# A change to a kernel

A Trainium2 kernel in raw Bass. Each change is traced through the code before it is run; then its result is given, and at the end why.

## The inputs

From the reference program:

~~~python
D_MODEL = 2048
BATCH = 1
SEQ = 256
DEPTH = 1
DEC_BATCH = 8
DEC_SEQ = 1
PAST_LEN = 2048
PAGE_SIZE = 128
A_HEADS = 12
A_HD = 64
A_W = A_HEADS * A_HD
BRANCHES = ((128, 1), (512, 4), (2048, 16))
MAX_WIN = max(w for w, _ in BRANCHES)
A_SCALE = A_HD ** -0.5
NUM_BUCKETS = 32
MAX_DISTANCE = MAX_WIN
POOL_WINDOWS = (2, 4, 8, 16)
POOL_G = len(POOL_WINDOWS)
POOL_W = D_MODEL - A_W
POOL_C = POOL_W // POOL_G
POOL_HIST = max(POOL_WINDOWS) - 1
IN_W = 3 * A_W + POOL_W
N_MEM = 256
X_HEADS = 4
X_HD = 128
X_W = X_HEADS * X_HD
X_SCALE = X_HD ** -0.5
N_GROUPS = 4
E_PER_GROUP = 8
N_EXPERTS = N_GROUPS * E_PER_GROUP
TOP_K = 2
D_EXPERT = 512
MOE_BLOCK = 128
EPS = 1e-6
kernel_name = "hymba_dilated_pool_hmoe_step"
~~~

The reference program's inputs, by name, type and shape:

~~~text
x_prompt: float32 [1, 256, 2048]
x_sample: float32 [8, 1, 2048]
cache_win_k: float32 [1, 8, 2048, 12, 64]
cache_win_v: float32 [1, 8, 2048, 12, 64]
state_pool: float32 [1, 8, 15, 1280]
cache_mem_k: float32 [1, 8, 256, 4, 128]
cache_mem_v: float32 [1, 8, 256, 4, 128]
mem_prompt: float32 [1, 256, 2048]
rel_bias: float32 [32, 12]
norm_mix_g: float32 [1, 2048]
w_in: float32 [1, 2048, 3584]
q_norm_g: float32 [1, 64]
k_norm_g: float32 [1, 64]
pool_w: float32 [1, 4, 320, 320]
pool_scale: float32 [1, 1280]
w_out: float32 [1, 2048, 2048]
norm_cross_g: float32 [1, 2048]
norm_mem_g: float32 [1, 2048]
w_cq: float32 [1, 2048, 512]
w_ck: float32 [1, 2048, 512]
w_cv: float32 [1, 2048, 512]
cq_norm_g: float32 [1, 128]
ck_norm_g: float32 [1, 128]
w_co: float32 [1, 512, 2048]
norm_ffn_g: float32 [1, 2048]
w_rg: float32 [1, 2048, 4]
b_rg: float32 [1, 4]
w_re: float32 [1, 2048, 32]
b_re: float32 [1, 32]
w_e_gate: float32 [1, 32, 2048, 512]
w_e_up: float32 [1, 32, 2048, 512]
w_e_down: float32 [1, 32, 512, 2048]
~~~

## The kernel

This version passes the check below. Parts that the changes do not touch are left out, as marked.

~~~python
from contextlib import ExitStack
import math
import numpy as np
import concourse.bass as bass
from concourse import mybir
F32 = mybir.dt.float32
I32 = mybir.dt.int32
U32 = mybir.dt.uint32
ALU = mybir.AluOpType
ACT = mybir.ActivationFunctionType
AX = mybir.AxisListType
P = 128
D = 2048
KT = D // P
SEQ = 256
PT = SEQ // P
NB = 8
TOK = SEQ + NB
H, HD = 12, 64
AW = H * HD
POOL_WINDOWS = (2, 4, 8, 16)
PG, PC = 4, 320
PW = PG * PC
HIST = 15
IN_W = 3 * AW + PW
NCH = IN_W // 512
WB = 2048
NM = 256
XH, XD = 4, 128
XW = XH * XD
NG, EG = 4, 8
NE = NG * EG
# ... lines 33 to 35 left out
BLK = 32
OVB = 2 * TOK // BLK
NBLK = NE + OVB
NBUCKET, MAXD = 32, 2048
# ... lines 40 to 50 left out
        mult = sum(1 for w, s in BRANCHES if 0 <= d <= w and d % s == 0)
# ... lines 52 to 59 left out
NDEC = sum(DEC_ROWS)
DEC_DIST = ([P - r for r in range(P)] + [512 - 4 * r for r in range(96)] + [0] + [2048 - 16 * r for r in range(96)])
VG = 3
# ... lines 63 to 70 left out
NCORR = sum(n for _, _, n in CORR)
CONST_W = dict(ident=P, tri=P, moe=NE + NE + 3 + OVB + BLK, corr=NCORR, pools=PG * NB, flip=P, hmask=VC, sel=VG * NB,
               ohp=384, ohs=NDEC)
# ... lines 74 to 79 left out
def constants():
# ... lines 81 to 94 left out
    for g, lo, n in CORR:
        part("corr")[:, lo:lo + n] = POOL_WINDOWS[g] / (1.0 + np.arange(n))
    ps = part("pools").reshape(P, PG, NB)
    for g, w in enumerate(POOL_WINDOWS):
        for b in range(NB):
            ps[b * HIST + HIST - (w - 1):b * HIST + HIST, g, b] = 1.0 / w
    for g in range(VG):
        for b in range(NB):
            for hh in range(4):
                part("hmask")[32 * g + 4 * b + hh, HD * hh:HD * hh + HD] = 1.0
                part("sel")[32 * g + 4 * b + hh, NB * g + b] = 1.0
# ... lines 106 to 115 stand in the diff
           + ["kT"] * KT + ["rsum"] + ["qsum"] * 4 + ["xturn"] * 2 + ["xval", "xsturn", "xturn", "xval", "xsvals", "xturn", "xval",
                                                              "xsturned", "xval"])
def nth(order, name, j=0):
    return [i for i, x in enumerate(order) if x == name][j] + 1
def hybrid_decoder_layer(nc, a):
    with ExitStack() as ctx:
        def sem(name):
            return ctx.enter_context(nc.semaphore(name))
# ... lines 124 to 127 left out
        ring = sb("ring", [P, 3, 8192])
        xT = sb("xT", [P, KT, TOK])
        hreg = sb("hreg", [P, KT * TOK])
        Z = sb("Z", [P, 12576])
        qkm = sb("qkm", [P, 4096])
        ident = sb("ident", [P, P])
        tri = sb("tri", [P, P])
# ... lines 135 to 137 left out
        moec = sb("moec", [P, 2 * NE + 3 + OVB + BLK])
        poolsc = sb("poolsc", [P, PG, NB])
        corr = sb("corr", [P, NCORR])
        sel = sb("sel", [P, VG * NB])
        gT = sb("gT", [P, NGAIN])
        gE = sb("gE", [P, KT])
        gqk = sb("gqk", [P, 2, HD])
        gck = sb("gck", [P, 1, XD])
        st = sb("st", [P, 160])
        rbc = sb("rbc", [P, TOK])
        wr = sb("wr", [P, KT, 36])
        b36 = sb("b36", [P, 36])
# ... lines 150 to 157 left out
        dg = Z[:, 10368:10752].rearrange("p (t n) -> p t n", t=3)
        hmT = slot2[:, 0:KT * NM].rearrange("p (k t) -> p k t", k=KT)
        rb = psm[:, 0, 0:H]
        rbs = psm[:, 0, 16:144].rearrange("p (i h) -> p i h", i=4)
        bias = slot2[:, 4608:4608 + H * SEQ].rearrange("p (h j) -> p h j", h=H)
        bias_flat = slot2[:, 4608:4608 + H * SEQ]
        biasS = slot2[:, 7680:7680 + NDEC]
        flip = slot2[:, 8192 - P:8192]
        hankel = qkm[:, 0:H * SEQ]
        ohp = qkm[:, 0:384]
        ohs = qkm[:, 384:384 + NDEC]
# ... lines 169 to 172 left out
        mk = Z[:, 10752:11776].rearrange("p (t n) -> p t n", t=2)
# ... lines 174 to 195 left out
        CK, CV, IN0 = 0, 1, 2
        POOLW = IN0 + NCH
        WOUT = POOLW + 1
        CQ, CO = WOUT + 4, WOUT + 5
# ... lines 200 to 243 left out
        first_landed, const_landed = sem("first_landed"), sem("const_landed")
        x_landed = [sem(f"x_landed{i}") for i in range(3)]
        mem_landed = [sem("mem_landed0"), sem("mem_landed1")]
        w_landed = [sem("w_landed0"), sem("w_landed1")]
        v_filled, v_freed = sem("v_filled"), sem("v_freed")
        a_filled, a_freed = sem("a_filled"), sem("a_freed")
        dve_seq = sem("dve_seq")
        squared, mean_ready, root_ready = sem("squared"), sem("mean_ready"), sem("root_ready")
        scales_ready, diag_ready = sem("scales_ready"), sem("diag_ready")
        h_ready = sem("h_ready")
        zeros_ready, pads_ready = sem("zeros_ready"), sem("pads_ready")
# ... lines 255 to 261 stand in the diff
        val_landed = [sem(f"val_landed{i}") for i in range(3)]
        keys_used, vals_used = sem("keys_used"), sem("vals_used")
        s_biased, s_exped, s_probs = sem("s_biased"), sem("s_exped"), sem("s_probs")
        pvals_zero = sem("pvals_zero")
# ... lines 266 to 283 left out
        gu_landed, gu_used = [sem("gu_landed0"), sem("gu_landed1")], [sem("gu_used0"), sem("gu_used1")]
# ... lines 285 to 291 left out
        def cc(name, p=P):
            lo, hi = CONST_AT[name]
            return cdr[0:p, lo:hi]
        def wk(i):
            return ring[:, i % 2, :].rearrange("p (k n) -> p k n", k=KT)
        def piece_landed(eng, i):
            eng.wait_ge(w_landed[i % 2], 16 * (i // 2 + 1))
        def v_at(name, j=0):
            return nth(V_ORDER, name, j)
        def a_at(name, j=0):
            return nth(A_ORDER, name, j)
        N_FIRST, N_CONST = 7, 18
        SQ_OUT, SQ_CQ, SQ_CO = 10, 10 + KT, 14 + KT
        def piece_used(eng, i):
            if i in (CK, CV):
                eng.wait_ge(v_filled, v_at(("ck", "cv")[i]))
            elif i < IN0 + 4:
                eng.wait_ge(v_filled, v_at("in", i - IN0))
            elif i < POOLW:
                eng.wait_ge(a_filled, a_at("u", 4 * (i - IN0 - 4) + 1))
            elif i == POOLW:
                eng.wait_ge(a_filled, a_at("map", UT - 1))
            elif i < CQ:
                eng.wait_ge(v_filled, v_at("out", 4 * (i - WOUT) + 3))
            elif i == CQ:
                eng.wait_ge(v_filled, v_at("cq", 3))
# ... lines 318 to 325 left out
        def _(sp):
            def big(i):
                if i >= 2:
                    piece_used(sp, i - 2)
                dst = wk(i)
                if IN0 <= i < POOLW:
                    n = i - IN0
                    src = a["w_in"][0][:, 512 * n:512 * n + 512].rearrange("(k p) n -> p k n", p=P)
                elif i == POOLW:
                    dst, src = pw, a["pool_w"][0].rearrange("g c d -> (g c) d").rearrange("(k p) d -> p k d", p=P)
                elif WOUT <= i < CQ:
                    n = i - WOUT
                    src = a["w_out"][0][:, 512 * n:512 * n + 512].rearrange("(k p) n -> p k n", p=P)
                else:
                    src = a[{CK: "w_ck", CV: "w_cv", CQ: "w_cq", CO: "w_co"}[i]][0].rearrange("(k p) n -> p k n", p=P)
                    if i == CO:
                        dst = ring[:, i % 2, :].rearrange("p (k n) -> p k n", k=XH)
                sp.dma_start(dst, src).then_inc(w_landed[i % 2], 16)
            sp.dma_start(ident[:], cc("ident")).then_inc(first_landed, 16)
            for i, g in enumerate(("norm_mix_g", "norm_mem_g", "norm_cross_g", "norm_ffn_g")):
                sp.dma_start(grow[KT * i:KT * i + KT], a[g][0].rearrange("(k p) -> k p", p=P)).then_inc(first_landed, 16)
            sp.dma_start(grow[4 * KT:4 * KT + UT], a["pool_scale"][0].rearrange("(k p) -> k p", p=P)).then_inc(first_landed, 16)
# ... lines 348 to 369 stand in the diff
            sp.dma_start(b36[:, NG:36], a["b_re"].to_broadcast([P, NE])).then_inc(router_landed, 16)
            sp.wait_ge(v_freed, v_at("bias", 0))
            sp.dma_start(bias_dram[:, :], brow[0:H, :]).then_inc(brow_stored, 16)
            sp.wait_ge(brow_stored, 16)
            sp.wait_ge(v_freed, v_at("bias", 1))
            sp.dma_start(hankel.rearrange("p (h j) -> p h j", h=H),
                         bass.AP(tensor=bias_dram.tensor, offset=0, ap=[[1, P], [384, H], [1, SEQ]]))\
                .then_inc(bias_landed, 16)
            big(IN0)
            big(IN0 + 1)
            sp.wait_ge(mk_normed, 3)
            sp.dma_start(a["mem_k_prompt"][0, 0].rearrange("(t p) h e -> p t (h e)", p=P), mk).then_inc(mem_stored, 16)
# ... lines 382 to 392 left out
            sp.wait_ge(a_freed, a_at("sin", 4))
            sp.wait_ge(v_freed, v_at("in", 4))
            for dst, src in ((a["win_v_prompt"][0, 0].rearrange("(t p) h e -> p t (h e)", p=P), z[:, 0:2, 2 * AW:3 * AW]),
                             (a["win_v_sample"][0, :, WB - 1].rearrange("b h e -> b (h e)"), z[0:NB, 2, 2 * AW:3 * AW])):
                sp.dma_start(dst, src).then_inc(rows_stored, 16)
            big(IN0 + 6)
            big(POOLW)
            sp.dma_start(state[0:NB * HIST, :], a["state_pool"][0].rearrange("b s n -> (b s) n")).then_inc(state_landed, 16)
            sp.wait_ge(v_filled, v_at("score", 11))
            sp.dma_start(hmask, cc("hmask")).then_inc(hmask_landed, 16)
            big(WOUT)
            sp.wait_ge(a_freed, a_at("uout", 3))
            for lo, n, r in ((0, AW, 32), (AW, PW - AW, 64)):
                rows = z[r:r + 32, 2, 2 * AW:2 * AW + n]
                sp.dma_start(a["pool_prompt"][0, 0, :, lo:lo + n], rows[32 - NB - HIST:32 - NB]).then_inc(rows_stored, 16)
                sp.dma_start(a["pool_sample"][0, :, HIST - 1, lo:lo + n], rows[32 - NB:32]).then_inc(rows_stored, 16)
            for i in range(WOUT + 1, CO + 1):
                big(i)
            def gate_up(i, e, half):
                for m in range(2):
                    w = a[("w_e_gate", "w_e_up")[m]][0]
                    src = w[e] if isinstance(i, int) else w[bass.ds(e, 1)].rearrange("o k n -> (o k) n")
                    sp.dma_start(ring[:, half, 4096 * m:4096 * m + 4096].rearrange("p (k n) -> p k n", k=8),
                                 src.rearrange("(p k) n -> p k n", k=KT)[:, 8 * half:8 * half + 8, :])\
                        .then_inc(gu_landed[half], 16)
            def down(i, e):
                src = a["w_e_down"][0][e] if isinstance(i, int) else a["w_e_down"][0][bass.ds(e, 1)].rearrange("o k n -> (o k) n")
# ... lines 420 to 430 left out
            sp.wait_ge(v_filled, v_at("xsscore"))
            down(0, 0)
            sp.wait_ge(a_filled, a_at("xval", 3))
# ... lines 434 to 447 left out
            for t in range(3):
                sp.wait_ge(x_final, t + 1)
                if t < 2:
                    sp.dma_start(a["y_prompt"][0, t * P:(t + 1) * P, :], x3[:, t, :]).then_inc(stored, 16)
# ... lines 452 to 469 stand in the diff
                pool.dma_start(buf[0:96, 1], c[WB - 512:WB - P].rearrange("(r q) n -> r q n", q=4)[:, 0]).then_inc(landed, 16)
                pool.dma_start(buf[0:96, 2], c[0:1536].rearrange("(r q) n -> r q n", q=16)[:, 0]).then_inc(landed, 16)
                pool.dma_start(buf[96:97, 1], new).then_inc(landed, 16)
            def key_rows(b):
                if b >= 2:
                    pool.wait_ge(keys_used, b - 1)
                window_rows(0, b, kbuf[b % 2], key_landed[b % 2],
                            a["win_k_sample"][0, b, WB - 1:WB].rearrange("s h e -> s (h e)"))
                pool.dma_start(qrep[:, b % 2], qs_dram[b:b + 1, :].to_broadcast([P, AW])).then_inc(key_landed[b % 2], 16)
            def value_rows(b):
                if b >= 3:
                    pool.wait_ge(vals_used, b - 2)
                window_rows(1, b, vbuf[b % 3], val_landed[b % 3], z[b:b + 1, 2, 2 * AW:3 * AW])
# ... lines 483 to 505 stand in the diff
                value_rows(b)
            pool.wait_ge(v_filled, v_at("score", 11))
# ... lines 508 to 522 stand in the diff
                pool.wait_ge(a_filled, a_at("kT", 2 * b - 3))
# ... lines 524 to 543 stand in the diff
            mm = nc.tensor.matmul
            turn = nc.tensor.transpose
            def vbank(name):
                nonlocal nv
                if nv >= 4:
                    pe.wait_ge(v_freed, nv - 3)
                assert nv >= len(V_ORDER) or V_ORDER[nv] == name, (nv, name, V_ORDER[nv])
                nv += 1
                return VB[(nv - 1) % 4]
            def abank(name):
                nonlocal na
                if na >= 4:
                    pe.wait_ge(a_freed, na - 3)
                assert A_ORDER[na] == name, (na, name, A_ORDER[na])
                na += 1
                return AB[(na - 1) % 4]
            def all_emptied():
                pe.wait_ge(v_freed, nv)
                pe.wait_ge(a_freed, na)
            def project(xt, w, tile, bk, filled, n=512):
                for k in range(KT):
                    last = mm(bk[:, 0:n], xt[:, k, tile * P:tile * P + P], w[:, k, 0:n], start=(k == 0), stop=(k == KT - 1))
                last.then_inc(filled, 1)
            def project_sample(w, bk, n):
                for k in range(KT):
                    for c in range(4):
                        last = mm(bk[32 * c:32 * c + NB, 0:n], hT[:, k, SEQ:TOK], w[:, k, n * c:n * c + n],
                                  start=(k == 0), stop=(k == KT - 1))
                last.then_inc(a_filled, 1)
            pe.wait_ge(first_landed, 16 * N_FIRST)
            turn(vbank("gains")[:, 0:NGAIN], grow, ident[0:NGAIN, 0:NGAIN]).then_inc(v_filled, 1)
            for t in range(2):
                pe.wait_ge(mem_landed[t], 16)
            for j in range(8):
                bk = vbank("mem")
                for i in range(2):
# ... lines 580 to 585 stand in the diff
                bk = abank("x")
                for t in range(2):
                    turn(bk[:, P * t:P * t + P], xraw[:, t, P * k:P * k + P], ident[:])
                turn(bk[:, SEQ:TOK], xraw[0:NB, 2, P * k:P * k + P], ident[0:NB, 0:NB]).then_inc(a_filled, 1)
            pe.wait_ge(const_landed, 16 * N_CONST)
            pe.wait_ge(zeros_ready, 2)
            bk = vbank("bias")
            mm(bk[0:H, 0:384], rb[0:33], ohp[0:33, :], start=True, stop=True).then_inc(v_filled, 1)
            bk = vbank("bias")
            mm(bk[:, 0:NDEC], rbs[0:33].rearrange("p i h -> p (i h)"), ohs[0:33, :], start=True, stop=True)\
                .then_inc(v_filled, 1)
            pe.wait_ge(diag_ready, 1)
            bk = vbank("scale")
            for t in range(3):
# ... lines 600 to 609 stand in the diff
                for j in range(2):
                    for t in range(2):
                        last = turn(bk[:, P * (2 * j + t):P * (2 * j + t) + P],
                                    mk[:, t, P * (2 * pair + j):P * (2 * pair + j) + P], ident[:])
                last.then_inc(a_filled, 1)
            pe.wait_ge(h_ready, KT)
            for n in range(5):
                width = 512 if n < 4 else 256
                piece_landed(pe, IN0 + n)
# ... lines 619 to 621 left out
                if n == 1:
                    pe.wait_ge(bias_landed, 16)
                    for f in range(6):
                        mm(vbank("flip")[:, :], flip, hankel[:, 512 * f:512 * f + 512], start=True, stop=True)\
                            .then_inc(v_filled, 1)
            def channels(j):
# ... lines 628 to 634 left out
                last.then_inc(a_filled, 1)
            def channel_rows(first, end):
                pe.wait_ge(a_freed, a_at("u", end - 1))
# ... lines 638 to 640 left out
                last.then_inc(a_filled, 1)
            def turn_queries_keys():
                pe.wait_ge(qk_normed, 3)
                for s in range(2):
                    for pair in range(0, PAIRS, 2):
# ... lines 646 to 650 left out
                        last.then_inc(a_filled, 1)
            def score(p):
                if p == 0:
                    pe.wait_ge(a_freed, a_at("qk", 5))
                banks = [vbank("score"), vbank("score")]
                for lo, rows, n in ((0, slice(0, P), P), (P, slice(P, SEQ), SEQ)):
                    for i in range(2):
                        r = slice(64 * i, 64 * i + 64)
                        last = mm(banks[i][:, lo:lo + n], qkT[r, 0, p, rows], qkT[r, 1, p, 0:n], start=True, stop=True)
                        if lo:
                            last.then_inc(v_filled, 1)
            def turn_probs(p):
                pe.wait_ge(probs_ready, p + 1)
                for i in range(2):
# ... lines 665 to 667 left out
                    last.then_inc(a_filled, 1)
            def value(p):
                pe.wait_ge(a_freed, a_at("turn", 2 * p + 1))
# ... lines 671 to 675 left out
                last.then_inc(a_filled, 1)
# ... lines 677 to 705 left out
            for hf in range(2):
# ... lines 707 to 709 left out
                last.then_inc(v_filled, 1)
# ... lines 711 to 713 left out
            for hf in range(2):
# ... lines 715 to 718 left out
                last.then_inc(a_filled, 1)
# ... lines 720 to 730 left out
            last.then_inc(v_filled, 1)
            def pool_map(kt):
# ... lines 733 to 746 left out
                last.then_inc(a_filled, 1)
            pe.wait_ge(a_freed, a_at("sturn", 1))
            sv = vbank("svals")
            for b in range(NB):
# ... lines 751 to 755 left out
                last.then_inc(vals_used if b < NB - 1 else v_filled, 1)
# ... lines 757 to 759 left out
            pe.wait_ge(v_freed, v_at("svals"))
# ... lines 761 to 763 left out
            last.then_inc(a_filled, 1)
            for o in range(KT):
# ... lines 766 to 769 left out
                for i, k in enumerate([*range(PAIRS, KT), *range(PAIRS)]):
                    if o == 0 and k == PAIRS:
                        pe.wait_ge(a_freed, a_at("map", UT - 1))
                    if o == 0 and k == 0:
                        pe.wait_ge(a_freed, a_at("sel"))
                    last = mm(bk[:, 0:TOK], w[:, k, :], mix(k), start=(i == 0), stop=(i == KT - 1))
                last.then_inc(v_filled, 1)
# ... lines 777 to 782 left out
                last.then_inc(a_filled, 1)
            pe.wait_ge(acc_done, KT - 1)
            mm(abank("rsum")[:, 0:TOK], ones[:], acc, start=True, stop=True).then_inc(a_filled, 1)
            piece_landed(pe, CQ)
            def cross_query(h):
# ... lines 788 to 792 left out
                last.then_inc(v_filled, 1)
            def query_sum(h):
                pe.wait_ge(squared, SQ_CQ + h + 1)
                mm(abank("qsum")[:, 0:TOK], ones[:], sqq[h % 2], start=True, stop=True).then_inc(a_filled, 1)
            def cross_score(h):
# ... lines 798 to 801 left out
                last.then_inc(v_filled, 1)
# ... lines 803 to 831 left out
            pe.wait_ge(a_freed, a_at("kT", KT - 1))
# ... lines 833 to 836 left out
            last.then_inc(v_filled, 1)
# ... lines 838 to 843 left out
            last.then_inc(a_filled, 1)
            cross_turn(2)
            cross_value(1)
            pe.wait_ge(a_freed, a_at("xsturn"))
# ... lines 848 to 854 left out
            last.then_inc(a_filled, 1)
            cross_turn(3)
            cross_value(2)
            pe.wait_ge(a_freed, a_at("xsvals"))
            turn(abank("xsturned")[:, 0:P], osb, ident[:]).then_inc(a_filled, 1)
# ... lines 860 to 894 left out
            last.then_inc(v_filled, 1)
# ... lines 896 to 900 left out
            last.then_inc(v_filled, 1)
# ... lines 902 to 906 left out
            mm(bk[:, 0:96], tri[:], pairs, start=False, stop=True).then_inc(v_filled, 1)
            pe.wait_ge(over_cols_ready, 1)
            bk = vbank("over")
            mm(bk[:, 0:NE], ones[0:NE, :], rt[0:NE, 224:256], start=True, stop=True).then_inc(v_filled, 1)
# ... lines 911 to 956 left out
            def expert(i):
# ... lines 958 to 961 left out
                for half in range(2):
                    pe.wait_ge(gu_landed[half], 32 * (i + 1))
# ... lines 964 to 973 left out
                nc.tensor.transpose(pb[2][:, 0:P], hid, ident[:]).then_inc(hidT_filled, 1)
# ... lines 975 to 1009 left out
        def _(act):
            na = nroot = nsq = 0
            copy = nc.scalar.copy
            def filled(name):
                nonlocal na
                assert A_ORDER[na] == name, (na, name, A_ORDER[na])
                na += 1
                act.wait_ge(a_filled, na)
# ... lines 1018 to 1023 stand in the diff
                nc.scalar.activation(out, src, ACT.Square, **kw).then_inc(squared, 1)
            def roots(src, dst):
                nonlocal nroot
                nroot += 1
                act.wait_ge(mean_ready, nroot)
                nc.scalar.activation(dst, src, ACT.Sqrt).then_inc(root_ready, 1)
            def head_squares(rows, t, n, width, dump, heads):
                square(dump[0:n, 0:width], rows[0:n, t, 0:width])
                roots(st[0:n, 32:32 + heads], st[0:n, 64:64 + heads])
            act.wait_ge(zeros_ready, 2)
# ... lines 1034 to 1056 stand in the diff
                width = 512 if n < 4 else 256
                if n == 3:
                    act.wait_ge(a_freed, na)
                    act.wait_ge(v_freed, v_at("in", 2))
                    for done, t in enumerate((2, 0, 1)):
                        if done:
# ... lines 1063 to 1074 stand in the diff
                    r, lo = (32, 2 * AW + P * j) if j < 6 else (64, 2 * AW + P * (j - 6))
                    last = copy(z[r:r + 32, 2, lo:lo + P], bk[0:32, P * (j - first):P * (j - first) + P])
                freed(last)
            def exps(p):
                act.wait_ge(biased, p + 1)
                for i in range(2):
                    q = 4 * (p % 2) + 2 * i
                    for j, (lo, hi) in enumerate(((0, P), (P, 3 * P))):
# ... lines 1083 to 1130 left out
            for hf in range(2):
                bk = filled("sturn")
                for t, n in enumerate(DEC_ROWS):
                    src = bk[0:n, P * t:P * t + P].rearrange("p (i x) -> p i x", i=4)[:, :, 0:H].rearrange("p i (g s) -> p i g s", g=VG)
# ... lines 1135 to 1138 left out
            for j in range(UT):
                freed(nc.scalar.mul(mixP[:, j, :], filled("map")[:, 0:TOK], gT[:, 4 * KT + j:4 * KT + j + 1]))
            freed(copy(z[:, :, 0:2 * TOK].rearrange("p g (i t) -> p g i t", i=2)[:, :, :, SEQ:TOK],
                       filled("sel")[:, 0:2 * VG * NB].rearrange("p (i g b) -> p g i b", i=2, g=VG)))
            def tile_square(o, added, at, base):
                act.wait_ge(added, at)
                if o >= 3:
                    act.wait_ge(acc_done, base + o - 2)
# ... lines 1147 to 1152 stand in the diff
            root_of("rsum", rbc[:], D)
            def query_square(h):
                act.wait_ge(v_filled, v_at("cq", h))
                square(sqq[h % 2], VB[(v_at("cq", h) - 1) % 4][:, 0:TOK])
            def query_root(h):
                if h:
                    act.wait_ge(q_ready, h)
                root_of("qsum", rq, XD)
            def cross_exps(h):
                act.wait_ge(biased, PAIRS + h + 1)
                bk, q = VB[(v_at("xscore", h) - 1) % 4], 4 * (h % 2)
                for j in range(2):
                    last = nc.scalar.activation(xprb[:, h % 2, NM * j:NM * j + NM], bk[:, NM * j:NM * j + NM], ACT.Exp,
                                                bias=st[:, 96 + q + j:97 + q + j], scale=-1.0, accum_out=st[:, 104 + q + j:105 + q + j])
                last.then_inc(exped, 1)
            def cross_turned(h):
                freed(copy(xprT[:, h % 2, :], filled("xturn")[:, :]))
            def cross_value(h):
# ... lines 1171 to 1176 stand in the diff
            query_square(3)
            query_root(2)
            query_root(3)
            cross_exps(0)
            cross_exps(1)
# ... lines 1182 to 1186 left out
            nc.scalar.activation(xps, VB[(v_at("xsscore") - 1) % 4][:, 0:NM], ACT.Exp, bias=st[:, 112:113], scale=-1.0,
                                 accum_out=st[:, 114:115]).then_inc(s_exped, 1)
            cross_value(0)
            bk = filled("xsturn")[:, 0:2 * P].rearrange("p (t h c) -> p t h c", t=2, h=XH)
            act.wait_ge(own_zero, 1)
            for t in range(2):
                last = copy(p_flat[:, t, :, 0:NB * NB:NB + 1], bk[:, t, :, 0:NB])
            freed(last)
# ... lines 1195 to 1200 stand in the diff
            cross_value(3)
            assert na == len(A_ORDER)
            def rows_back(j):
                for t in range(3):
                    n = P if t < 2 else NB
                    act.wait_ge(back_filled, 3 * j + t + 1)
# ... lines 1207 to 1218 stand in the diff
                n = P if t < 2 else NB
                nc.scalar.mul(xn[0:n, t, :].rearrange("p (k m) -> p k m", k=KT), x3[0:n, t, :].rearrange("p (m k) -> p k m", k=KT),
                              st[0:n, 9 + t:10 + t]).then_inc(xn_ready, 1)
            act.wait_ge(exp_in, 1)
# ... lines 1223 to 1225 left out
            def rows_out(i):
                act.wait_ge(xe_filled, i + 1)
                nc.scalar.copy(xe, pb[0][:, :]).then_inc(xe_ready, 1)
            def expert(i):
                act.wait_ge(gu_used[1], i + 1)
                nc.scalar.activation(ge, pb[1][:, 0:P], ACT.Exp, scale=-1.0).then_inc(gate_exp, 1)
                act.wait_ge(hidT_filled, i + 1)
                nc.scalar.copy(aT, pb[2][:, 0:P]).then_inc(hidT_ready, 1)
                rows_out(i + 1)
                act.wait_ge(gt_filled, i + 1)
                nc.scalar.copy(GT, pb[2][:, 0:TOK]).then_inc(gt_ready, 1)
                act.wait_ge(dn_used, i + 1)
                nc.scalar.copy(yo, pb[3][:, :]).then_inc(yo_ready, 1)
# ... lines 1239 to 1246 left out
        def _(dve):
            nv = nseq = nroot = nsq = 0
            V = nc.vector
            TT = V.tensor_tensor
            def filled(name=None):
                nonlocal nv
                assert name is None or V_ORDER[nv] == name, (nv, name, V_ORDER[nv])
                nv += 1
                dve.wait_ge(v_filled, nv)
                return VB[(nv - 1) % 4]
            def freed(ins):
                ins.then_inc(v_freed, 1)
# ... lines 1259 to 1267 left out
            def mean_root(sums, mean, root, inv, n):
                V.tensor_scalar(mean, sums, 1.0 / n, EPS, ALU.mult, ALU.add).then_inc(mean_ready, 1)
                rooted()
                link(V.reciprocal(inv, root))
            def head_norm(rows, t, n, heads, width, squares, gains, done):
                nonlocal nsq
                nsq += 1
                dve.wait_ge(squared, nsq)
# ... lines 1276 to 1289 left out
            V.memset(rbs[0:32].rearrange("p i h -> p (i h)"), 0.0).then_inc(zeros_ready, 1)
# ... lines 1291 to 1294 left out
            V.memset(rb[32:33], 1.0)
            link(V.memset(rbs[32:33].rearrange("p i h -> p (i h)"), 1.0))
            dve.nop().then_inc(zeros_ready, 1)
            freed(V.tensor_copy(gT[:], filled("gains")[:, 0:NGAIN]))
            dve.wait_ge(v_freed, nv)
            link(V.tensor_scalar(gT[:, NGAIN - 1:NGAIN], gT[:, NGAIN - 1:NGAIN], -XD ** -0.5, None, ALU.mult))
# ... lines 1301 to 1325 stand in the diff
            dve.wait_ge(v_freed, nv)
            dve.wait_ge(a_freed, a_at("cv"))
            dve.nop().then_inc(mk_normed, 1)
            V.memset(kbuf[0][96:P, 1:3], 0.0)
            V.memset(kbuf[1][96:P, 1:3], 0.0).then_inc(pads_ready, 1)
            def project(n, width=512):
                freed(V.tensor_copy(z[:, 1, 512 * n:512 * n + width], filled("in")[:, 0:width]))
# ... lines 1333 to 1341 left out
                freed(V.tensor_scalar(bias_flat[:, 512 * f:512 * f + 512], filled("flip")[:, :], -1.0, None, ALU.mult))
            project(2)
            dve.wait_ge(v_freed, nv)
            dve.wait_ge(a_freed, a_at("sin", 2))
# ... lines 1346 to 1352 left out
            def enter(p):
                if p >= 2:
                    dve.wait_ge(a_filled, a_at("turn", 2 * (p - 2) + 1))
# ... lines 1356 to 1361 left out
                dve.wait_ge(v_freed, nv)
                dve.nop().then_inc(biased, 1)
            def normalise(p):
# ... lines 1365 to 1372 left out
                dve.nop().then_inc(probs_ready, 1)
            S0, S1 = sums[:, 0], sums[:, 1]
            def pool_sums(tiles, levels, only_last=None):
                j0, n = tiles[0], len(tiles)
                link(TT(S0[:, 0:n, 1:UC], uT[:, j0:j0 + n, 1:UC], uT[:, j0:j0 + n, 0:UC - 1], ALU.add))
                for lv in range(1, levels):
                    src, dst = (S0, S1) if lv % 2 else (S1, S0)
# ... lines 1380 to 1391 left out
            dve.wait_ge(a_freed, a_at("qk", 5))
            for p in range(5):
# ... lines 1394 to 1396 left out
                if p == 4:
                    dve.wait_ge(a_freed, a_at("u", 2))
                    dve.wait_ge(a_filled, a_at("uout", 0))
# ... lines 1400 to 1406 left out
            for hf in range(2):
                bk = filled("sscore")
                freed(V.tensor_tensor_reduce(psm[:, hf, :], bk[:, 0:NDEC], biasS, 1.0, -3 * NEG, ALU.add, ALU.min, st[:, 112 + hf:113 + hf]))
                dve.wait_ge(v_freed, nv)
                dve.nop().then_inc(s_biased, 1)
            dve.wait_ge(a_filled, a_at("uout", 1))
# ... lines 1413 to 1418 left out
            dve.wait_ge(a_freed, a_at("u", 7))
            dve.wait_ge(a_filled, a_at("uout", 2))
# ... lines 1421 to 1424 left out
            dve.wait_ge(a_filled, a_at("val", 5))
# ... lines 1426 to 1434 left out
            dve.wait_ge(v_freed, nv)
            dve.nop().then_inc(pooled, 1)
            pool_sums((8, 9), 4)
            pool_mean(3, 0, P, 8, 0, 2)
            dve.nop().then_inc(pooled, 1)
# ... lines 1440 to 1442 left out
            TT(wr[:], wr[:], gT[:, 3 * KT:4 * KT].unsqueeze(2).to_broadcast([P, KT, 36]), ALU.mult).then_inc(wr_scaled, 1)
            def add_squares(o, base, done):
                dve.wait_ge(squared, base + o + 1)
# ... lines 1446 to 1449 left out
            for o in range(KT):
                freed(TT(xT[:, o, :], filled("out")[:, 0:TOK], xT[:, o, :], ALU.add))
                if o == 2:
                    dve.wait_ge(a_filled, a_at("sel"))
# ... lines 1454 to 1458 left out
            dve.wait_ge(a_freed, a_at("rsum"))
            link(V.reciprocal(rbc[:], rbc[:]))
            scaled_rows(2)
            def query_norm(h):
                bk = filled("cq")
                dve.wait_ge(a_freed, a_at("qsum", h))
# ... lines 1465 to 1467 left out
                dve.wait_ge(v_freed, nv)
                dve.nop().then_inc(q_ready, 1)
            def cross_least(h):
                dve.wait_ge(v_filled, v_at("xscore", h))
# ... lines 1472 to 1476 left out
            def cross_normalise(h):
# ... lines 1478 to 1483 left out
                dve.nop().then_inc(v_freed, 1)
# ... lines 1485 to 1495 left out
            V.tensor_copy(q_flat[:, :, 0:NB * NB:NB + 1], xqT[:, :, SEQ:TOK]).then_inc(qown_ready, 1)
# ... lines 1497 to 1501 left out
            dve.wait_ge(v_filled, v_at("xsscore"))
            V.tensor_reduce(st[:, 112:113], VB[(v_at("xsscore") - 1) % 4][:, 0:NM], AX.X, ALU.min).then_inc(s_biased, 1)
# ... lines 1504 to 1507 left out
            dve.nop().then_inc(v_freed, 1)
            V.tensor_scalar(xps, xps, st[:, 122:123], None, ALU.mult).then_inc(s_probs, 1)
            for o in range(KT):
                dve.wait_ge(co_filled, o + 1)
                TT(xT[:, o, :], pb[o % 4][:, 0:TOK], xT[:, o, :], ALU.add).then_inc(co_added, 1)
# ... lines 1513 to 1696 left out
~~~

## The check

Each version is built for the chip and then run in the instruction-level simulator with its race detector on. The run must end, and the outputs must be finite and agree with the reference within bounds. A version can fail by a data race, a semaphore race, a deadlock, NaN or inf, wrong values, a read of memory that it has not written, or a refusal by the build. The simulator fills memory that was never written with NaN and refuses most reads of bytes that still belong to an earlier tile.

## Change 1, to the kernel above

~~~diff
--- before.py
+++ after.py
@@ -106,10 +106,10 @@
     part("ohp")[0:NBUCKET + 1] = bias_columns([255 - v for v in range(384)])
     part("ohs")[0:NBUCKET + 1] = bias_columns(DEC_DIST)
     return c
-V_ORDER = (["gains"] + ["mem"] * 8 + ["bias"] * 2 + ["scale"] + ["ck", "cv", "in", "in"] + ["flip"] * 6 + ["in"] * 3
+V_ORDER = (["gains"] + ["mem"] * 8 + ["ck"] + ["bias"] * 2 + ["scale"] + ["cv", "in", "in"] + ["flip"] * 6 + ["in"] * 3
            + ["score"] * 12 + ["sscore"] * 2 + ["state", "svals"] + ["out"] * KT + ["cq"] * 4 + ["xscore"] * 4
            + ["xsscore", "ssum", "logits", "pos", "over"])
-A_ORDER = (["x"] * 16 + ["ck", "cv"] + ["mk"] * 2 + ["in", "sin"] * 5
+A_ORDER = (["ck"] + ["x"] * 16 + ["cv"] + ["mk"] * 2 + ["in", "sin"] * 5
            + ["u"] + ["qk"] * 6 + ["u", "u"] + ["turn"] * 2 + ["u", "uout", "val"] + ["turn"] * 2
            + ["u", "val"] + ["turn"] * 2 + ["u", "uout", "val"] + ["turn"] * 2 + ["u", "val"] + ["turn"] * 2
            + ["u", "val"] + ["turn"] * 2 + ["u", "uout", "val"] + ["sturn"] * 2 + ["u", "uout"] + ["map"] * UT + ["sel"]
@@ -255,7 +255,7 @@
         brow_stored, bias_landed = sem("brow_stored"), sem("bias_landed")
         qk_normed, mk_normed = sem("qk_normed"), sem("mk_normed")
         sample_stored, keys_stored, rows_stored, stored = sem("sample_stored"), sem("keys_stored"), sem("rows_stored"), sem("stored")
-        copied = sem("copied")
+        copied, history_copied = sem("copied"), sem("history_copied")
         biased, exped, probs_ready = sem("biased"), sem("exped"), sem("probs_ready")
         state_landed, hmask_landed = sem("state_landed"), sem("hmask_landed")
         key_landed = [sem(f"key_landed{i}") for i in range(2)]
@@ -348,22 +348,10 @@
             sp.dma_start(grow[4 * KT + UT:NGAIN], a["cq_norm_g"]).then_inc(first_landed, 16)
             for t in range(2):
                 sp.dma_start(memr[:, t], a["mem_prompt"][0, P * t:P * t + P]).then_inc(mem_landed[t], 16)
+            big(CK)
             for t in range(2):
                 sp.dma_start(xraw[:, t], a["x_prompt"][0, P * t:P * t + P]).then_inc(x_landed[t], 16)
             sp.dma_start(xraw[0:NB, 2], a["x_sample"][:, 0]).then_inc(x_landed[2], 16)
-            big(CK)
-            for dst, src in ((rb[0:NBUCKET], a["rel_bias"]), (ohp[0:33], cc("ohp", 33)), (ohs[0:33], cc("ohs", 33)),
-                             (tri[:], cc("tri")), (flip, cc("flip")), (moec[:], cc("moe")), (corr[:], cc("corr")),
-                             (poolsc[:].rearrange("p g b -> p (g b)"), cc("pools")), (sel[:], cc("sel"))):
-                sp.dma_start(dst, src).then_inc(const_landed, 16)
-            sp.wait_ge(zeros_ready, 1)
-            for i in range(4):
-                sp.dma_start(rbs[0:NBUCKET, i, 0:H], a["rel_bias"]).then_inc(const_landed, 16)
-            for i, g in enumerate(("q_norm_g", "k_norm_g")):
-                sp.dma_start(gqk[:, i, :], a[g].to_broadcast([P, HD])).then_inc(const_landed, 16)
-            sp.dma_start(gck[:, 0, :], a["ck_norm_g"].to_broadcast([P, XD])).then_inc(const_landed, 16)
-            sp.dma_start(b36[:, 0:NG], a["b_rg"].to_broadcast([P, NG])).then_inc(const_landed, 16)
-            sp.dma_start(gE[:], a["norm_ffn_g"][0].rearrange("(p k) -> p k", k=KT)).then_inc(const_landed, 16)
             big(CV)
             for w, lo, n in (("w_rg", 0, NG), ("w_re", NG, NE)):
                 sp.dma_start(wr[:, :, lo:lo + n], a[w][0].rearrange("(k p) n -> p k n", p=P)).then_inc(router_landed, 16)
@@ -452,18 +440,14 @@
                 else:
                     sp.dma_start(a["y_sample"][:, 0], x3[0:NB, 2, :]).then_inc(stored, 16)
             sp.wait_ge(stored, 3 * 16)
-            sp.wait_ge(copied, (2 * NB + 1) * 16)
+            sp.wait_ge(copied, 4 * NB * 16)
+            sp.wait_ge(history_copied, 16)
             sp.wait_ge(sample_stored, 2 * 16)
             sp.wait_ge(keys_stored, 16)
             sp.wait_ge(rows_stored, 6 * 16)
             sp.wait_ge(mem_stored, 2 * 16)
         @block.gpsimd
         def _(pool):
-            def cache_copy(i):
-                b, kv = i // 2, i % 2
-                src = a[("cache_win_k", "cache_win_v")[kv]][0, b, 1:WB].rearrange("s h e -> (s h e)")
-                dst = a[("win_k_sample", "win_v_sample")[kv]][0, b, 0:WB - 1].rearrange("s h e -> (s h e)")
-                pool.dma_start(dst.rearrange("(p f) -> p f", p=96), src.rearrange("(p f) -> p f", p=96)).then_inc(copied, 16)
             def window_rows(kv, b, buf, landed, new):
                 c = a[("cache_win_k", "cache_win_v")[kv]][0, b].rearrange("s h e -> s (h e)")
                 pool.dma_start(buf[:, 0], c[WB - P:WB]).then_inc(landed, 16)
@@ -483,23 +467,25 @@
             def memory_rows(kv, b, buf, landed):
                 c = a[("cache_mem_k", "cache_mem_v")[kv]][0, b].rearrange("(t p) h e -> p t (h e)", p=P)
                 pool.dma_start(buf, c).then_inc(landed, 16)
-            for i in range(5):
-                piece_landed(pool, CV + i)
-                cache_copy(i)
+            for dst, src in ((rb[0:NBUCKET], a["rel_bias"]), (ohp[0:33], cc("ohp", 33)), (ohs[0:33], cc("ohs", 33)),
+                             (tri[:], cc("tri")), (flip, cc("flip")), (moec[:], cc("moe")), (corr[:], cc("corr")),
+                             (poolsc[:].rearrange("p g b -> p (g b)"), cc("pools")), (sel[:], cc("sel"))):
+                pool.dma_start(dst, src).then_inc(const_landed, 16)
+            pool.wait_ge(zeros_ready, 1)
+            for i in range(4):
+                pool.dma_start(rbs[0:NBUCKET, i, 0:H], a["rel_bias"]).then_inc(const_landed, 16)
+            for i, g in enumerate(("q_norm_g", "k_norm_g")):
+                pool.dma_start(gqk[:, i, :], a[g].to_broadcast([P, HD])).then_inc(const_landed, 16)
+            pool.dma_start(gck[:, 0, :], a["ck_norm_g"].to_broadcast([P, XD])).then_inc(const_landed, 16)
+            pool.dma_start(b36[:, 0:NG], a["b_rg"].to_broadcast([P, NG])).then_inc(const_landed, 16)
+            pool.dma_start(gE[:], a["norm_ffn_g"][0].rearrange("(p k) -> p k", k=KT)).then_inc(const_landed, 16)
             pool.wait_ge(pads_ready, 1)
             pool.wait_ge(mem_stored, 2 * 16)
             pool.wait_ge(sample_stored, 2 * 16)
             key_rows(0)
             key_rows(1)
-            piece_landed(pool, IN0 + 4)
-            cache_copy(5)
-            key_rows(2)
-            key_rows(3)
-            piece_landed(pool, IN0 + 5)
-            cache_copy(6)
-            for b in range(4, 7):
+            for b in range(2, NB):
                 key_rows(b)
-            key_rows(7)
             pool.wait_ge(a_freed, a_at("sin", 4))
             for b in range(2):
                 pool.wait_ge(keys_used, NB - 1 + b)
@@ -508,15 +494,12 @@
             value_rows(2)
             for b in range(3, NB):
                 value_rows(b)
-            pool.dma_start(a["pool_sample"][0, :, 0:HIST - 1], a["state_pool"][0, :, 1:HIST]).then_inc(copied, 16)
+            pool.dma_start(a["pool_sample"][0, :, 0:HIST - 1], a["state_pool"][0, :, 1:HIST]).then_inc(history_copied, 16)
             pool.wait_ge(v_freed, v_at("svals"))
             for b in range(2):
                 memory_rows(0, b, xk[b], xk_landed[b])
             for b in range(2):
                 memory_rows(1, b, xv[b], xv_landed)
-            piece_landed(pool, WOUT + 1)
-            cache_copy(7)
-            cache_copy(9)
             pool.wait_ge(a_filled, a_at("map", UT - 1))
             pool.wait_ge(rows_stored, 6 * 16)
             for b in range(2, NB):
@@ -524,20 +507,8 @@
                 memory_rows(0, b, xk[b % 2], xk_landed[b % 2])
                 if b < 7:
                     memory_rows(1, b, xv[b], xv_landed)
-                if b in (3, 5):
-                    piece_landed(pool, WOUT + (b + 1) // 2)
-                    cache_copy(9 + (b - 1) // 2)
-                    if b == 3:
-                        cache_copy(8)
             pool.wait_ge(v_filled, v_at("out", KT - 1))
             memory_rows(1, 7, xv[7], xv_landed)
-            piece_landed(pool, CQ)
-            cache_copy(12)
-            piece_landed(pool, CO)
-            cache_copy(13)
-            for i in range(14, 16):
-                pool.wait_ge(gu_landed[0], 32)
-                cache_copy(i)
         @block.tensor
         def _(pe):
             nv = na = 0
@@ -580,6 +551,12 @@
                     for t in range(2):
                         last = turn(bk[:, NM * i + P * t:NM * i + P * t + P], memr[:, t, P * (2 * j + i):P * (2 * j + i) + P], ident[:])
                 last.then_inc(v_filled, 1)
+            def memory(i, name):
+                piece_landed(pe, i)
+                project(hmT, wk(i), 0, abank(name), a_filled)
+                project(hmT, wk(i), 1, vbank(name), v_filled)
+            pe.wait_ge(v_freed, v_at("mem", 7))
+            memory(CK, "ck")
             for t in range(3):
                 pe.wait_ge(x_landed[t], 16)
             for k in range(KT):
@@ -600,10 +577,7 @@
                 n = P if t < 2 else NB
                 last = mm(bk[:, P * t:P * t + n], ones[0:n, :], dg[0:n, t, 0:n], start=True, stop=True)
             last.then_inc(v_filled, 1)
-            for i, name in ((CK, "ck"), (CV, "cv")):
-                piece_landed(pe, i)
-                project(hmT, wk(i), 0, abank(name), a_filled)
-                project(hmT, wk(i), 1, vbank(name), v_filled)
+            memory(CV, "cv")
             pe.wait_ge(mk_normed, 2)
             for pair in range(2):
                 bk = abank("mk")
@@ -1018,6 +992,14 @@
                 return AB[(na - 1) % 4]
             def freed(ins):
                 ins.then_inc(a_freed, 1)
+            def cache_copy(i):
+                b, kv = i // 2, i % 2
+                src = a[("cache_win_k", "cache_win_v")[kv]][0, b, 1:WB].rearrange("s h e -> s (h e)")
+                dst = a[("win_k_sample", "win_v_sample")[kv]][0, b, 0:WB - 1].rearrange("s h e -> s (h e)")
+                n = 16 * ((WB - 1) // 16)
+                act.dma_start(dst[0:n].rearrange("(p q) n -> p (q n)", q=16), src[0:n].rearrange("(p q) n -> p (q n)", q=16))\
+                    .then_inc(copied, 16)
+                act.dma_start(dst[n:WB - 1], src[n:WB - 1]).then_inc(copied, 16)
             def square(out, src, **kw):
                 nonlocal nsq
                 nsq += 1
@@ -1034,23 +1016,26 @@
             for t in range(2):
                 act.wait_ge(mem_landed[t], 16)
                 square(hreg[:, D * t:D * t + D], memr[:, t], accum_out=st[:, 12 + t:13 + t])
-            for k in range(KT):
-                freed(copy(xT[:, k, :], filled("x")[:, 0:TOK]))
+            roots(st[:, 15:17], st[:, 18:20])
             for t in range(3):
                 n = P if t < 2 else NB
+                act.wait_ge(x_landed[t], 16)
                 act.wait_ge(squared, nsq - 1)
                 square(hreg[0:n, D * (t % 2):D * (t % 2) + D], xraw[0:n, t], accum_out=st[0:n, t:t + 1])
-            roots(st[:, 15:17], st[:, 18:20])
             roots(st[:, 3:6], st[:, 6:9])
             act.wait_ge(scales_ready, 1)
             freed(nc.scalar.mul(mk[:, 0, :], filled("ck")[:, :], st[:, 21:22]))
-            act.wait_ge(a_freed, na)
+            cache_copy(0)
+            for k in range(KT):
+                freed(copy(xT[:, k, :], filled("x")[:, 0:TOK]))
+            act.wait_ge(a_freed, a_at("ck"))
             act.wait_ge(v_freed, v_at("ck"))
             for t in range(2):
                 if t:
                     act.wait_ge(mk_normed, t)
                 head_squares(mk, t, P, XW, msq, XH)
             freed(nc.scalar.mul(mv[:, 0, :], filled("cv")[:, :], st[:, 21:22]))
+            cache_copy(1)
             for pair in range(2):
                 freed(copy(mkT[:, 2 * pair:2 * pair + 2, :].rearrange("p j t -> p (j t)"), filled("mk")[:, :]))
             for n in range(5):
@@ -1063,12 +1048,15 @@
                             act.wait_ge(qk_normed, done)
                         head_squares(z, t, P if t < 2 else NB, 2 * AW, sq, 2 * H)
                 freed(copy(z[:, 0, 512 * n:512 * n + width], filled("in")[:, 0:width]))
+                cache_copy(2 + n)
                 bk, w = filled("sin"), width // 4
                 for c in range(4):
                     last = copy(z[0:NB, 2, 512 * n + w * c:512 * n + w * c + w], bk[32 * c:32 * c + NB, 0:w])
                 freed(last)
             def channels(j):
                 freed(copy(uT[:, j, PAD:UW], filled("u")[:, 0:TOK]))
+                if j == 6:
+                    cache_copy(7)
             def channel_rows(first, end):
                 bk = filled("uout")
                 for j in range(first, end):
@@ -1147,6 +1135,8 @@
                 square(acc if o == 0 else sqx[o % 2], xT[:, o, :])
             for o in range(KT):
                 tile_square(o, v_freed, v_at("out", o), 0)
+                if o in (2, 6, 10):
+                    cache_copy(8 + (o - 2) // 4)
                 freed(copy(KT8[:, o // 2, :, P * (o % 2):P * (o % 2) + P], filled("kT")[:, :].rearrange("p (h m) -> p h m", h=XH)))
             def root_of(name, dst, n):
                 freed(nc.scalar.activation(dst, filled(name)[:, 0:TOK], ACT.Sqrt, bias=st[:, 24:25], scale=1.0 / n))
@@ -1171,6 +1161,7 @@
                 freed(copy(oT[:, h, 0:SEQ], filled("xval")[:, 0:SEQ]))
             query_square(0)
             query_square(1)
+            cache_copy(11)
             query_root(0)
             query_square(2)
             query_root(1)
@@ -1195,6 +1186,7 @@
             cross_turned(2)
             cross_value(1)
             freed(copy(osb, filled("xsvals")[:, 0:XD]))
+            cache_copy(12)
             cross_turned(3)
             cross_value(2)
             freed(copy(oT[:, :, SEQ:TOK], filled("xsturned")[:, 0:P].rearrange("p (h c) -> p h c", h=XH)[:, :, 0:NB]))
@@ -1207,12 +1199,15 @@
                     copy(x3[0:n, t, 512 * j:512 * j + 512], pb[5 + t][0:n, :]).then_inc(back_copied, 1)
             for o in range(KT):
                 tile_square(o, co_added, o + 1, KT - 1)
+                if o in (5, 10):
+                    cache_copy(13 + o // 10)
                 if o >= 6 and o % 4 == 2:
                     rows_back((o - 6) // 4)
             act.wait_ge(logits_filled, 1)
             copy(LT, pb[4][0:36, 0:TOK]).then_inc(logits_copied, 1)
             roots(st[:, 3:6], st[:, 6:9])
             rows_back(3)
+            cache_copy(15)
             act.wait_ge(scale_ready, 1)
             act.wait_ge(back_copied, 12)
             for t in range(3):
@@ -1301,25 +1296,25 @@
             for j in range(8):
                 freed(TT(hmT[:, 2 * j:2 * j + 2, :], filled("mem")[:, :].rearrange("p (i t) -> p i t", i=2),
                          gT[:, KT + 2 * j:KT + 2 * j + 2].unsqueeze(2).to_broadcast([P, 2, NM]), ALU.mult))
+            dve.wait_ge(squared, 2)
+            mean_root(st[:, 12:14], st[:, 15:17], st[:, 18:20], st[:, 21:23], D)
+            dve.nop().then_inc(scales_ready, 1)
+            nsq = 5
+            dve.wait_ge(squared, nsq)
+            mean_root(st[:, 0:3], st[:, 3:6], st[:, 6:9], st[:, 9:12], D)
+            for t in range(3):
+                last = V.tensor_scalar(dg[:, t, :], ident[:], st[:, 9 + t:10 + t], None, ALU.mult)
+            last.then_inc(diag_ready, 1)
+            freed(V.tensor_scalar(mk[:, 1, :], filled("ck")[:, :], st[:, 22:23], None, ALU.mult))
             dve.wait_ge(const_landed, 16 * N_CONST)
             freed(V.tensor_copy(brow[0:H, :], filled("bias")[0:H, 0:384]))
             freed(V.tensor_scalar(biasS, filled("bias")[:, 0:NDEC], -1.0, None, ALU.mult))
             V.tensor_scalar(gqk[:, 0, :], gqk[:, 0, :], -HD ** -0.5, None, ALU.mult)
-            nsq = 5
-            dve.wait_ge(squared, nsq)
-            mean_root(st[:, 12:14], st[:, 15:17], st[:, 18:20], st[:, 21:23], D)
-            dve.nop().then_inc(scales_ready, 1)
-            mean_root(st[:, 0:3], st[:, 3:6], st[:, 6:9], st[:, 9:12], D)
-            for t in range(3):
-                last = V.tensor_scalar(dg[:, t, :], ident[:], st[:, 9 + t:10 + t], None, ALU.mult)
-            last.then_inc(diag_ready, 1)
             freed(V.tensor_copy(rbc[:], filled("scale")[:, 0:TOK]))
             dve.wait_ge(v_freed, nv)
             dve.wait_ge(a_freed, a_at("x", KT - 1))
             scaled_rows(0)
             V.memset(uT[:, :, 0:PAD], 0.0)
-            freed(V.tensor_scalar(mk[:, 1, :], filled("ck")[:, :], st[:, 22:23], None, ALU.mult))
-            dve.wait_ge(v_freed, nv)
             for t in range(2):
                 head_norm(mk, t, P, XH, XD, msq, gck, mk_normed)
             freed(V.tensor_scalar(mv[:, 1, :], filled("cv")[:, :], st[:, 22:23], None, ALU.mult))
~~~

### Trace

1. The diff in order.
 - `V_ORDER`: "ck" moves ahead of "bias". `A_ORDER`: "ck" moves ahead of the 16 "x". These set the PSUM bank rotation and every `v_at`/`a_at`.
 - New semaphore `history_copied`.
 - SP: `big(CK)` goes before the x loads. The 18 constant DMAs and the `zeros_ready` wait leave SP. The final wait on `copied` becomes 4·8·16, plus `history_copied` 16.
 - Pool: it gains the constant DMAs and loses all `cache_copy` calls and their `piece_landed` waits. The history DMA signals `history_copied`.
 - PE: `memory(CK)` runs before the x transposes, `memory(CV)` after "scale".
 - ACT: it gains `cache_copy` with two DMAs each, squares x and takes both roots before the x copies, frees "ck" first, and waits on `a_at("ck")` instead of `na`.
 - DVE: the two mean/root sequences are split and "ck" is drained before "bias". One `v_freed` wait is dropped.

2. Orders.
 - PE V fills: gains, mem×8, ck, bias, bias, scale, cv. DVE drains gains, mem×8, ck, bias, bias, scale, cv.
 - PE A fills: ck, x×16, cv, mk, mk. ACT drains ck, x×16, cv, mk.
 - Both match the lists, so the asserts hold.

3. PSUM rotation.
 - V ck has nv=9: bank 1, waits `v_freed` 6. The bias banks wait 7 and 8, scale (nv=12) waits 9, cv (nv=13) waits 10, which is DVE's ck.
 - A ck has na=0, no wait. x k=3 has na=4 and waits `a_freed` 1, ACT's ck. cv has na=17 and waits 14. Each reuse is covered by its previous reader.

4. Does a cycle arise, since x k=3 waits for ACT's ck?
 - ACT needs squares 1-2, then `mean_ready` 1. DVE gives that after `squared` 2 and its eight mem drains, which need only PE's mem fills.
 - ACT then squares x from `x_landed`, reaching 5. DVE gives `mean_ready` 2, ACT gives the root, and `scales_ready` is already posted.
 - PE's ck needs `v_freed` 9 and piece CK, whose load has no wait. ACT frees ck and PE continues.
 - DVE's `const_landed` wait follows its ck drain. Pool's constants need only `zeros_ready` 1, posted by DVE's early memset. No cycle.

5. Operands of the early ck product.
 - `hmT` is written by DVE's eight mem drains. `pe.wait_ge(v_freed, v_at("mem", 7))` is 9, gains plus eight, so all of `hmT` is complete.
 - The weights are in ring slot 0 and `piece_landed` waits 16. IN0 reuses slot 0 after `v_filled` 10, the second ck project, which follows the A-side one in PE order.

6. Statistics.
 - `square` for x: t=0 waits `squared` 1, then 2, then 3. Each target half of `hreg` was last dumped two squares earlier, so it is ordered.
 - `roots(st[:, 15:17], st[:, 18:20])` reads the mean DVE just wrote, ordered by `mean_ready` 1. x uses 3:6 and 6:9 after 2.
 - ACT reads `st[:, 21:22]` after `scales_ready`, which follows a `link` of the reciprocal. DVE reads `st[:, 22:23]` and `st[:, 9+t]` after linked reciprocals too. The Trainium skill's VectorE page says a same-engine read-after-write needs a semaphore; `link` stands in the old code for this purpose.
 - DVE's `dg` reads `ident`. DVE has waited on the gains fill, and PE made that only after `first_landed` 112.

7. The first `mk` square.
 - It reads `mk[:, 0]` (ACT); the second reads `mk[:, 1]` (DVE). `a_at("ck")`=1 and `v_at("ck")`=10 cover both writes.
 - DVE's dropped wait: before `head_norm` there is still `dve.wait_ge(v_freed, nv)` after "scale", with nv=13, covering the ck drain at 10.
 - DVE `nsq` is 5, so `head_norm` waits 6, the first mk square.

8. Could the t=0 dump into `msq` now come too early? `v_freed` 10 no longer implies that DVE did the bias, rbc and `scaled_rows(0)` work.
 - The placement of `msq` is in a left-out line.
 - The old code ran this dump unordered with the store of `brow` and the load of `hankel` (`qkm[:, 0:3072]`), so it is outside both and thus outside `ohp`/`ohs` (705 columns).
 - hT, biasS and the uT pads, written before it and used later, must be outside it as well.
 - That leaves only `dg` and `rb`/`rbs` as short-lived neighbours, and no printed line puts `msq` there. The t=1 dump waits `mk_normed` 1, which follows all of that DVE work.

9. Constants on Pool.
 - Count: 9+4+2+1+1+1 = 18, matching `N_CONST`. Each destination was previously loaded with no wait beyond `zeros_ready` 1, kept for `rbs`. `rb[32:33]` is a different partition from `rb[0:32]`.
 - No cast or PSUM operand appears. PE waits 288 and `zeros_ready` 2 before bias; DVE waits 288 before `gqk`.
 - CV no longer follows `zeros_ready` on SP, but it writes ring slot 1, and `rbs` is in `psm`.

10. Waits lost on Pool: `piece_landed` for CV..IN0+3, IN0+4, IN0+5, WOUT+1 and on, and `gu_landed[0]` 32 before the last two copies.
 - Key rows 0 and 1 still wait `pads_ready`, `mem_stored`, `sample_stored`. Rows from 2 wait `keys_used`; values wait `a_freed` sin 4, `keys_used` 7 and 8, and score 11.
 - Memory rows wait svals, then map and `rows_stored`, then `kT` 2b-3. WOUT+2 landing implied only out 3, an earlier point than the `kT` fills that remain. Nothing printed depended on the lost waits.

11. `cache_copy` on ACT.
 - Calls: 0; 1; 2..6 for n=0..4; 7 at j=6; o=2,6,10 give 8,9,10; 11; 12; o=5 gives 13+0, o=10 gives 13+1; 15. Every index 0..15 comes once, provided the channel loop reaches j=6, as the ten "u" fills require.
 - n = 16·127 = 2032. The first DMA is [127, 12288], the second rows 2032..2046, 15 rows. Together 2047 rows, disjoint from row WB-1.
 - Both are far below the 65,535 descriptors per engine of the Trainium skill's DMA page.
 - Increments: 16·2·16 = 512 = 4·8·16. Only the full total is waited for, so no partial count can satisfy it. `history_copied` has one DMA and one wait of 16.

12. Semaphore totals further on: squares are 2+3+2+3 = 10, equal to `SQ_OUT`. SP's `v_at("bias", 0)` becomes 11, DVE's first bias drain, so `brow` is complete when stored.

13. Weighing: orders, counts and waits agree. The riskiest new access is the early `msq` dump, whose overlap with live data cannot be shown. The early `hmT` read is closed by `pe.wait_ge(v_freed, v_at("mem", 7))`. The forecast is a pass, with a data race over `msq` as the main residual risk.

Verdict before the run: it passes the check (chance of passing: 80 in 100).

### Result

The version passed the check. It also gave the right result on a Trainium2 chip.

## Why change 1 passed

A near version failed with a data race:

~~~text
RaceCondition: Single-core race (core 0)
READ(ring) without proper synchronization with prior op WRITE(ring) which is DVE instruction #14, but this READ is only synchronized with DVE instructions through #13.
Prior Instruction I-3628 : DVE TensorTensor wait:S[v_filled]>=6 out=[dt.float32@ring_set+18432:[[24576, 128], [1, 512]]] in=[dt.float32@pb1_set:[[512, 128], [1, 512]], dt.float32@gT_set+24:[[75, 128], [1, 2], [0, 256]]] op=AluOpType.mult  update:S[v_freed]++1
[cut]
~~~

From that version to this one:

~~~diff
--- before.py
+++ after.py
@@ -256,5 +256,5 @@
         qk_normed, mk_normed = sem("qk_normed"), sem("mk_normed")
         sample_stored, keys_stored, rows_stored, stored = sem("sample_stored"), sem("keys_stored"), sem("rows_stored"), sem("stored")
-        copied = sem("copied")
+        copied, history_copied = sem("copied"), sem("history_copied")
         biased, exped, probs_ready = sem("biased"), sem("exped"), sem("probs_ready")
         state_landed, hmask_landed = sem("state_landed"), sem("hmask_landed")
@@ -441,5 +441,6 @@
                     sp.dma_start(a["y_sample"][:, 0], x3[0:NB, 2, :]).then_inc(stored, 16)
             sp.wait_ge(stored, 3 * 16)
-            sp.wait_ge(copied, (4 * NB + 1) * 16)
+            sp.wait_ge(copied, 4 * NB * 16)
+            sp.wait_ge(history_copied, 16)
             sp.wait_ge(sample_stored, 2 * 16)
             sp.wait_ge(keys_stored, 16)
@@ -494,5 +495,5 @@
             for b in range(3, NB):
                 value_rows(b)
-            pool.dma_start(a["pool_sample"][0, :, 0:HIST - 1], a["state_pool"][0, :, 1:HIST]).then_inc(copied, 16)
+            pool.dma_start(a["pool_sample"][0, :, 0:HIST - 1], a["state_pool"][0, :, 1:HIST]).then_inc(history_copied, 16)
             pool.wait_ge(v_freed, v_at("svals"))
             for b in range(2):
@@ -555,4 +556,5 @@
                 project(hmT, wk(i), 0, abank(name), a_filled)
                 project(hmT, wk(i), 1, vbank(name), v_filled)
+            pe.wait_ge(v_freed, v_at("mem", 7))
             memory(CK, "ck")
             for t in range(3):
~~~

The weak point is the "ck" product moved ahead of the x transposes. It reads all of `hmT`, which DVE fills in eight "mem" drains. PE's bank waits fall short: the last "mem" bank (nv=8) waits only `v_freed` 5, and `abank("ck")` at na=0 waits for nothing. `pe.wait_ge(v_freed, v_at("mem", 7))` waits 9, which is gains plus eight drains.

The near version lacks that line. It also counts the history DMA on `copied`; that difference does not touch `ring`, so it is not the fault reported. The message gives a DVE multiply with `S[v_filled]>=6`, bank pb1 and `gT_set+24`, which is the drain for j=4 (KT + 2·4 = 24). It posts `v_freed` 6, one past the 5 that PE had seen. The cut message does not show the reader. By the counts it is the A-side CK matmul, since the V-side one waits `v_freed` 6 and so covers this drain.

Before the change, "ck" stood behind `pe.wait_ge(diag_ready, 1)`, posted by DVE after all "mem" drains. The move lost that cover.

The rule comes from the message and the code: a reader on another engine needs a wait that reaches the last write it uses. The architecture page agrees that engines synchronize only through semaphores. The simulator and the chip both passed this version; the near version on a chip is not run.

The trace in hindsight. The forecast was right. Step 5 decided it: the explicit wait equals 9, so every drain into `hmT` is complete. Step 3 had both halves of the hazard, the A-side bank without a wait and the V-side bank waiting only 6, but did not say that `hmT` would be uncovered without the added line. Step 8 rested on the left-out placement of `msq` and inferred disjointness from the earlier kernel; the pass settles that doubt for the simulator, and the chip run gave the right result. The trace did not ask whether the earlier writes of `mk` overlap `xraw`, still being transposed; `mk` is printed at `Z[:, 10752:11776]`, but the placement of `xraw` is left out, and the detector raised nothing.

To carry over. When a matmul moves ahead of other work on its queue, recount which producer drains its bank waits really cover, and look for an unrelated wait, such as `diag_ready` here, that used to cover the rest.
